# A change to a kernel

A Trainium2 kernel in raw Bass. Each change is traced through the code before it is run; then its result is given, and at the end why.

## The inputs

From the reference program:

~~~python
D_MODEL = 1024
BATCH = 1
SEQ = 1024
DEPTH = 1
DEC_BATCH = 1
DEC_SEQ = 512
PAST_LEN = 128
N_META = 16
GRID_W = 64
HEAD_DIM = 64
NA_HEADS = 8
NA_WIDTH = NA_HEADS * HEAD_DIM
NA_MAX_KH = 8
NA_KW = 16
DIFF_HEADS = 4
DIFF_WIDTH = DIFF_HEADS * 2 * HEAD_DIM
MIX_WIDTH = NA_WIDTH + DIFF_WIDTH
PROJ_WIDTH = 3 * NA_WIDTH + 3 * DIFF_WIDTH
Q_BLOCK = 128
ROPE_THETA = 10000.0
N_EXPERTS = 16
EC_CAPACITY_FACTOR = 2
D_FF_EXPERT = 2048
RMS_EPS = 1e-6
SUBLN_EPS = 1e-5
kernel_name = 'hymba_na_diffattn_ec_encoder'
_drawn_inputs = setup_inputs
def setup_inputs(seed: int = 0) -> dict:
    key = jax.random.key(seed)
    ks = jax.random.split(key, 20)
    f32 = jnp.float32
    nrm = lambda k, shape, s: jax.random.normal(k, shape, f32) * s
    return {
        'x_prompt': nrm(ks[0], (BATCH, SEQ, D_MODEL), 1.0),
        'x_sample': nrm(ks[1], (DEC_BATCH, DEC_SEQ, D_MODEL), 1.0),
        'meta_tokens': nrm(ks[2], (N_META, D_MODEL), 1.0),
        'norm_mix': 1.0 + nrm(ks[3], (DEPTH, D_MODEL), 0.01),
        'w_in': nrm(ks[4], (DEPTH, D_MODEL, PROJ_WIDTH), D_MODEL ** -0.5),
        'na_rpb': nrm(ks[5], (DEPTH, NA_HEADS, 2 * NA_MAX_KH - 1, 2 * NA_KW - 1), 0.02),
        'na_meta_bias': nrm(ks[6], (DEPTH, NA_HEADS, N_META), 0.02),
        'lambda_q1': nrm(ks[7], (DEPTH, HEAD_DIM), 0.1),
        'lambda_k1': nrm(ks[8], (DEPTH, HEAD_DIM), 0.1),
        'lambda_q2': nrm(ks[9], (DEPTH, HEAD_DIM), 0.1),
        'lambda_k2': nrm(ks[10], (DEPTH, HEAD_DIM), 0.1),
        'diff_subln': 1.0 + nrm(ks[11], (DEPTH, 2 * HEAD_DIM), 0.01),
        'w_out': nrm(ks[12], (DEPTH, MIX_WIDTH, D_MODEL), MIX_WIDTH ** -0.5),
        'norm_ffn': 1.0 + nrm(ks[13], (DEPTH, D_MODEL), 0.01),
        'w_router': nrm(ks[14], (DEPTH, D_MODEL, N_EXPERTS), D_MODEL ** -0.5),
        'w_gate': nrm(ks[15], (DEPTH, N_EXPERTS, D_MODEL, D_FF_EXPERT), D_MODEL ** -0.5),
        'w_up': nrm(ks[16], (DEPTH, N_EXPERTS, D_MODEL, D_FF_EXPERT), D_MODEL ** -0.5),
        'w_down': nrm(ks[17], (DEPTH, N_EXPERTS, D_FF_EXPERT, D_MODEL), D_FF_EXPERT ** -0.5),
        'final_norm': 1.0 + nrm(ks[18], (D_MODEL,), 0.01),
    }
def setup_inputs(seed=0):
    import zlib
    import numpy as np
    out = dict(_drawn_inputs(seed))
    spreads = {}
    factors = {'norm_mix': 4.65,
     'na_rpb': 8.0,
     'na_meta_bias': 8.0,
     'lambda_k1': 14.103,
     'lambda_q2': 5.126,
     'lambda_k2': 8.0,
     'diff_subln': 6.807,
     'norm_ffn': 4.663,
     'final_norm': 33.461,
     'lambda_q1': 4.076}
    for name, (base, spread) in spreads.items():
        noise = np.random.default_rng([zlib.crc32(name.encode()), seed]).standard_normal(out[name].shape)
        drawn = base * np.exp(spread * noise) if base else spread * noise
        out[name] = __import__('jax').numpy.asarray(drawn.astype(out[name].dtype))
    for name, factor in factors.items():
        out[name] = (out[name] * factor).astype(out[name].dtype)
    return out
~~~

## The kernel

This version passes the check below. Parts that the changes do not touch are left out, as marked.

~~~python
from contextlib import ExitStack
import numpy as np
import concourse.bass as bass
from concourse import mybir
f32 = mybir.dt.float32
f32r = mybir.dt.float32r
u32 = mybir.dt.uint32
ALU = mybir.AluOpType
ACT = mybir.ActivationFunctionType
AX = mybir.AxisListType
P = 128
D = 1024
KD = D // P
N_META = 16
GRID_W = 64
DH = 64
NA_HEADS = 8
N_PROMPT, N_SAMPLE = 1024, 512
N_REAL = N_PROMPT + N_SAMPLE
FULL = N_REAL // P
TAIL = 2 * N_META
NTOK = N_REAL + TAIL
NT = FULL + 1
PT = N_PROMPT // P
NA_W = 512
PROJ = 3072
UNITS = 4
N_EXP = 16
# ... lines 29 to 33 left out
KH, KW = 8, 16
# ... lines 35 to 39 left out
FCH = 256
# ... lines 41 to 44 left out
NRAW, NW = 4, 6
MIXR = 4
LEAD = 4
WIN, QW, QR = 32, 16, 8
# ... lines 49 to 53 left out
PADR = 8
BROWS = 16
VCH = 24
SLOT_DMAS = 2 * 5 + 3
CREDIT = 1
PART = (N_PROMPT + N_META) // 2
LANES = 80
ROUNDS_P = -(-CAP_P // 8)
ROUNDS_S = -(-CAP_S // 8)
EARLY = ROUNDS_P - ROUNDS_S
# ... lines 64 to 92 left out
def build(nc, x_all, w_in, w_out, w_router, w_gate, w_up, w_down, rpb, meta_bias, lambdas, vecs,
# ... lines 94 to 97 left out
    ROFF = 2 * KH - 1
    COFF = 2 * KW - 1
    FROWS = PADR + NA_HEADS * ROFF + PADR
    full_h = nc.dram_tensor("bias_full", (3, QW, FROWS, WIN), f32, kind="Internal")
    band_h = nc.dram_tensor("bias_band", (3, QW, NA_HEADS, BROWS, WIN), f32, kind="Internal")
    ctx = ExitStack()
    with ctx:
# ... lines 105 to 107 left out
        def at(name, shape, off, dt=f32):
# ... lines 109 to 132 left out
        nmax = R("nmax", [P, 2, 2])
# ... lines 134 to 170 left out
        v0 = R("v0", [P, NT, P])
# ... lines 172 to 181 left out
        vs = [v0, R("v1", [P, NT, P])]
        e_df = R("e_df", [P, 2, 2, N_PROMPT + N_META])
        et_df = R("et_df", [P, 2, 9 * P])
        nsm = R("nsm", [P, 2, NT * N_META])
        nmm = R("nmm", [P, 2, NT])
# ... lines 187 to 200 left out
        w_rt = R("w_rt", [P, KD, N_EXP])
# ... lines 202 to 213 left out
        h2T = R("h2T", [P, 2, KD, P])
        aff_all = R("aff_all", [N_EXP, NTOK])
        aff = R("aff", [LANES, N_SAMPLE + N_META])
        junk2 = R("junk2", [P, 2, D])
        lg_e = R("lg_e", [P, 2, N_EXP])
        lg_a = R("lg_a", [P, 2, N_EXP])
# ... lines 220 to 230 left out
        raw = R("raw", [P, NRAW, PIECE])
# ... lines 232 to 248 left out
        ps = ctx.enter_context(nc.psum_tensor("ps", [P, 8 * 512], f32))
        BANK = 512
# ... lines 251 to 280 left out
        mixs_d, mT_ready, mT_evac = sem("mixs_d"), sem("mT_ready"), sem("mT_evac")
# ... lines 282 to 288 left out
        affT_ready, affT_evac = sem("affT_ready"), sem("affT_evac")
        slots_ready, slotT_ready, idx_ready = sem("slots_ready"), sem("slotT_ready"), sem("idx_ready")
        flip_rows, rivals_done, rivals_ready = sem("flip_rows"), sem("rivals_done"), sem("rivals_ready")
        raw_in = [sem(f"raw_in{b}") for b in range(NRAW)]
        hi_done, lo_done = sem("hi_done"), sem("lo_done")
        idx_cp, gather_in = sem("idx_cp"), sem("gather_in")
# ... lines 295 to 316 left out
        CHUNKS = [(which, c) for which in range(3) for c in range(4)]
        NCH = len(CHUNKS)
        NA = na_steps()
        DFS = [diff_steps(u == UNITS - 1) for u in range(UNITS)]
        NS, DS = len(NA), len(DFS[0])
# ... lines 322 to 327 stand in the diff
            return NT * UNITS + NT * u + max(n - 1, 0)
        def stored_before(b, g):
            return (g - b) // MIXR + 1
        def last_store(T):
            return df_store(UNITS - 1, [n for n, x in enumerate(DFS[-1]) if x[0] == c_tile(T)][-1])
# ... lines 333 to 351 left out
        def exps(a, w):
            mid = KCOLS[0] + N_META
            return (slice(mid - N_META - w, mid), slice(mid, mid + N_META + w))[a]
# ... lines 355 to 357 left out
        def turned(row):
            return PT * 2 - 1 - row if row < PT * 2 else PT * 2 + FULL * 2 - 1 - row
# ... lines 360 to 372 left out
        def bcast(handle, off, dims):
            row = int(np.prod(handle.shape[1:]))
            return bass.AP(tensor=handle, offset=off, ap=[[row, handle.shape[0]]] + dims)
        @block.sync
        def _(sp):
# ... lines 378 to 406 left out
            for h, n, rows in FILLS:
                dst = bass.AP(tensor=h, offset=n * 1024, ap=[[1024, rows], [1, 1024]])
                sp.dma_start(dst, mask_fill[0:rows, :]).then_inc(fill_in, 16)
            load_x(5)
            def diagonal(ct, c, n, k0, off):
                src = bass.AP(tensor=rpb.tensor, offset=PADR * COFF + off, ap=[[0, n], [COFF, NA_HEADS * ROFF], [1, KW]])
                dst = bass.AP(tensor=full_h, offset=((ct * QW + c) * FROWS + PADR) * WIN + k0,
                              ap=[[FROWS * WIN + 1, n], [WIN, NA_HEADS * ROFF], [1, KW]])
                sp.dma_start(dst, src).then_inc(diag_in, 16)
            def edge(ct, c, n, k0):
                row0 = PADR - (n - 1)
                rows = NA_HEADS * ROFF + n - 1
                src = bass.AP(tensor=rpb.tensor, offset=row0 * COFF + KW - 1 - c, ap=[[COFF - 1, n], [COFF, rows], [1, KW]])
                dst = bass.AP(tensor=full_h, offset=((ct * QW + c) * FROWS + row0) * WIN + k0,
                              ap=[[(FROWS + 1) * WIN, n], [WIN, rows], [1, KW]])
                sp.dma_start(dst, src).then_inc(diag_in, 16)
# ... lines 423 to 435 left out
            src = bass.AP(tensor=full_h, offset=(PADR + 4) * WIN,
                          ap=[[FROWS * WIN, 3 * QW], [ROFF * WIN, NA_HEADS], [1, KH * WIN]])
            dst = bass.AP(tensor=band_h, offset=4 * WIN,
                          ap=[[NA_HEADS * BROWS * WIN, 3 * QW], [BROWS * WIN, NA_HEADS], [1, KH * WIN]])
            sp.dma_start(dst, src).then_inc(band_in, 16)
            load_x(11)
            load_x(12)
            def load_bias(i):
                u, ct, b = i // 3, i % 3, i % 2
                def piece(table, rows, at_col, r0, nr, row0, nrow):
                    for a in range(2):
                        h = 2 * u + a
                        first = PADR + h * ROFF if table is full_h else h * BROWS
                        src = bass.AP(tensor=table, offset=(ct * QW * rows + first + row0) * WIN,
                                      ap=[[WIN, nr], [rows * WIN, QW], [1, nrow * WIN]])
                        dst = bass.AP(tensor=bias, offset=(QW * r0 * 2 + b) * 2 * SLOT + a * (SLOT + N_META) + at_col,
                                      ap=[[4 * SLOT, nr * QW], [1, nrow * WIN]])
                        sp.dma_start(dst, src).then_inc(bias_in[b], 16)
# ... lines 454 to 462 left out
                for kind in range(3):
                    w = KCOLS[kind]
                    dst = bass.AP(tensor=bias, offset=b * 2 * SLOT + BOFF[kind] + w,
                                  ap=[[4 * SLOT, P], [SLOT - w, 2], [1, N_META]])
                    sp.dma_start(dst, meta_bias[2 * u:2 * u + 2, :].partition_broadcast(P)).then_inc(bias_in[b], 16)
            def swap_halves(u, c):
# ... lines 469 to 472 left out
                src = (qTs, kTs)[c // 4][u % 2]
                c0, c1 = QCOLS[c % 4]
                cols = slice(c0, c1)
                for q in range(4):
                    o = q ^ 1
                    sp.dma_start(swp[32 * q:32 * q + 32, 0:c1 - c0], src[32 * o:32 * o + 32, cols]).then_inc(swp_in, 16)
# ... lines 479 to 498 left out
            for u in range(UNITS):
                for s in range(NS + 2):
# ... lines 501 to 511 left out
                    if s >= 2:
# ... lines 513 to 518 left out
                        else:
                            dst = bass.AP(tensor=mix_d.tensor, offset=first_token(kind, block) * D + u * P,
                                          ap=[[GRID_W * D, QR], [D, QW], [1, P]])
                            sp.dma_start(dst, mix[:, g % MIXR, :]).then_inc(mix_out[g % MIXR], 16)
            def load_heads(T):
                b, rows, row = T % 2, c_rows(T), c_tile(T) * P
# ... lines 525 to 528 left out
                sp.dma_start(mixs[0:rows, b, :], mix_d[row:row + rows, :]).then_inc(mixs_in[b], 16)
            def load_residual(T):
                b, rows, row = T % 2, c_rows(T), c_tile(T) * P
                if T >= 2:
                    sp.wait_ge(x2_ready, T - 1)
                sp.dma_start(xr[0:rows, b, :], x_all[row:row + rows, :]).then_inc(xr_in[b], 16)
            for u in range(UNITS):
                if u == UNITS - 1:
                    sp.wait_ge(pj_ready, NCH * ITERS + CREDIT)
                    sp.dma_start(w_out_sb[:, :, :], w_out_v).then_inc(w_out_in, 16)
                    sp.dma_start(w_rt[:, :, :], w_router).then_inc(w_out_in, 16)
# ... lines 540 to 553 left out
            def c_stores(T):
                b, rows, row = T % 2, c_rows(T), c_tile(T) * P
                sp.wait_ge(x2_ready, T + 1)
                sp.dma_start(acc_d[row:row + rows, :], x2[0:rows, b, :]).then_inc(x2_out[b], 16)
                sp.wait_ge(xn2_ready, T + 1)
                sp.dma_start(h_d[row:row + rows, :], xn2[0:rows, b, :]).then_inc(xn2_out[b], 16)
# ... lines 560 to 562 left out
                load_heads(T)
            for T in range(NT):
                if T + 4 < NT:
                    load_heads(T + 4)
                if T + 2 < NT:
# ... lines 568 to 576 stand in the diff
                        src = (w_gate, w_up)[n % 2][one, :, c * FCH:(c + 1) * FCH].rearrange("o (k p) f -> p (o k) f", p=P)
                        dst = raw[:, n % NRAW, :].rearrange("p (k f) -> p k f", f=FCH)
                    else:
                        c = n - GU
# ... lines 581 to 586 stand in the diff
                sp.dma_start(xf[:, 2 * n:2 * n + 2, :],
                             acc_d[2 * n * P:(2 * n + 2) * P, :].rearrange("(t p) d -> p t d", p=P)).then_inc(xf_in[n], 16)
            with sp.Fori(0, PAIRS) as i:
                for b in range(2):
                    sp.wait_ge(y3, 2 * i + b + 1 + CREDIT)
                    sp.dma_start(y[bass.ds((2 * i + b) * P, P), :], yo[:, b, :]).then_inc(y_out[b], 16)
# ... lines 593 to 595 left out
        def _(act):
            own = Chain(act_own)
            def copy(out, in_, scale=1.0):
                return act.activation(out, in_, ACT.Copy, scale=scale)
            for started in (df_sq, affT_evac):
                act.sem_inc(started, CREDIT)
            act.wait_ge(lam_dot, 2)
            act.activation(lam_e[:, :], lam_s[:, :], ACT.Exp).then_inc(lam_exp, 1)
# ... lines 604 to 610 left out
            def h_part(t):
                b, rows = t % 2, x_rows(t)
                act.wait_ge(h_scaled, t + 1 + CREDIT)
                copy(hT_hi[:, :, t * P:t * P + rows], h_full[:, b, :, 0:rows]).then_inc(h_hi_done, 1)
            def split_wq(uu, j):
                act.wait_ge(w_qkv_in[j], 16 * (uu + 1))
                for h in range(2):
                    ks = slice(4 * h, 4 * h + 4)
                    copy(wq_hi[:, j, ks, :], wqkv[:, j, ks, :]).then_inc(wq_hi_done, 1)
            def evac(uu, n, bank):
# ... lines 621 to 625 left out
                if which == 2:
                    act.wait_ge(vt_ready, 4 * uu + c)
                    copy(vT[:, 0:c1 - c0], ps[:, off:off + c1 - c0]).then_inc(pj_evac, 1)
                elif which == 1 and uu < UNITS:
                    for r in range(6 * c, 6 * c + 6):
                        at_k = turned(r) * GRID_W
                        ins = copy(kTs[uu % 2][:, at_k:at_k + GRID_W],
                                   ps[:, off + (r - 6 * c) * GRID_W:off + (r - 6 * c + 1) * GRID_W])
                    if c == 3:
                        ins = copy(kTs[uu % 2][:, N_REAL:NTOK], ps[:, off + N_REAL - c0:off + NTOK - c0])
                    ins.then_inc(pj_evac, 1)
                elif which == 1:
                    copy(kTs[uu % 2][:, c0:c1], ps[:, off:off + c1 - c0]).then_inc(pj_evac, 1)
                elif uu >= UNITS:
                    copy(qTs[uu % 2][:, c0:c1], ps[:, off:off + c1 - c0], DH ** -0.5).then_inc(pj_evac, 1)
                else:
                    for kind in range(3):
                        r0, r1 = max(6 * c, QR * kind), min(6 * c + 6, QR * (kind + 1))
                        if r0 < r1:
                            src = ps[:, off + (r0 - 6 * c) * GRID_W:off + (r1 - 6 * c) * GRID_W]
                            dst = qTs[uu % 2][:, kind * QR * GRID_W:(kind + 1) * QR * GRID_W]
                            dst = dst.rearrange("p (b r k) -> p r b k", b=4, r=QR)
                            ins = copy(dst[:, r0 - QR * kind:r1 - QR * kind, :, :],
                                       src.rearrange("p (r b k) -> p r b k", b=4, k=QW), DH ** -0.5)
                    if c == 3:
                        ins = copy(qTs[uu % 2][:, N_REAL:NTOK], ps[:, off + N_REAL - c0:off + NTOK - c0], DH ** -0.5)
# ... lines 652 to 659 left out
            for n in range(NCH):
                if n + 5 < NT:
                    squares(n + 5)
                if n < NT - 4:
                    h_part(n + 3)
                if n == NT - 5:
# ... lines 666 to 668 left out
            for u in range(UNITS):
                for s in range(NS + 1):
# ... lines 671 to 678 left out
                    if s >= 1:
# ... lines 680 to 684 left out
                        if kind is not None:
                            w = KCOLS[kind]
                            copy(et_na[:, 0, 0:w], ps[:, 4 * BANK:4 * BANK + w]).then_inc(na_et_a, 1)
                    if s < NS:
                        ct, kind, block = NA[s]
                        rows, w = (TAIL, 0) if kind is None else (P, KCOLS[kind])
                        for a in range(2):
# ... lines 692 to 694 left out
                            act.activation(e_na[0:rows, exps(a, w)], e_na[0:rows, exps(a, w)], ACT.Exp,
                                           bias=nmax[0:rows, a, 0:1], scale=-1.0,
                                           accum_out=ssum[0:rows, s % 4, a:a + 1]).then_inc(na_e, 1)
            def split_wo(k):
                if k == 0:
                    act.wait_ge(w_out_in, 32)
                copy(wo_hi[:, k, :], w_out_sb[:, k, :]).then_inc(wo_hi_done, 1)
            for u in range(UNITS):
                last = u == UNITS - 1
                for s in range(DS + 3 + last):
                    if not last and 0 <= s - 1 < NCH:
                        evac(UNITS + u + 1, s - 1, 7)
                    if last and 4 <= s < 4 + KD:
# ... lines 708 to 712 left out
                    n = s - 3 - last
                    if 0 <= n < DS:
                        t, rows, keep, k0, kt = DFS[u][n]
                        act.wait_ge(df_mix, u * DS + n + 1 + CREDIT)
                        act.wait_ge(df_sq, u * DS + max(n - 1, 0) + CREDIT)
# ... lines 718 to 724 stand in the diff
                            act.wait_ge(df_t, u * DS + s - 1)
                        for c in range(2):
                            act.wait_ge(df_m, 2 * (u * DS + s) + c + 1)
# ... lines 728 to 734 stand in the diff
                        if n >= 2:
# ... lines 736 to 741 stand in the diff
                act.wait_ge(mT_ready, T + 1)
                if T >= 2:
                    act.wait_ge(o_ready, T - 1)
                for h in range(2):
                    k0 = h * KD // 2
                    src = ps[:, h * BANK:(h + 1) * BANK].rearrange("p (k r) -> p k r", r=P)
                    copy(mixT_hi[:, b, k0:k0 + KD // 2, 0:rows], src[:, :, 0:rows],
                         vec[:, 2 * KD + k0:2 * KD + k0 + 1]).then_inc(mixT_hi_done, 1)
# ... lines 750 to 760 stand in the diff
                if T >= 2:
                    act.wait_ge(rstd2_ready, T - 1)
                act.activation(junk2[0:rows, b, :], x2[0:rows, b, :], ACT.Square,
                               scale=D ** -0.5, accum_out=ms2[0:rows, b, :]).then_inc(ss2_ready, 1)
            def normed(T):
# ... lines 766 to 770 left out
                copy(xn2[0:rows, b, :], x2[0:rows, b, :], rstd[0:rows, b, :]).then_inc(xn2_ready, 1)
# ... lines 772 to 777 left out
            for T in range(NT):
                if T + 3 < NT:
                    mix_hi(T + 3)
                if T + 1 < NT:
                    normed(T + 1)
                softmax_rows(T)
                if T + 2 < NT:
                    squares2(T + 2)
            def split_hi(e, n):
                e, n = (e + 1, n - PIECES) if n >= PIECES else (e, n)
                act.wait_ge(raw_in[n % NRAW], 16 * (e * (PIECES // NRAW) + n // NRAW) + 16)
                freed(act, e, n)
                copy(w_hi[:, n % NW, :], raw[:, n % NRAW, :]).then_inc(hi_done, 1)
            def hidden_hi(e, m):
# ... lines 792 to 794 left out
                copy(hid[:, m, 0, :], hf[:, m % 2, :]).then_inc(hid_hi, 1)
            def xe_hi_part(turn):
                for k in range(KD):
                    act.wait_ge(xgT_ready, turn * (KD // 2) + k // 2 + 1)
                    off = (k // 2) * BANK + (k % 2) * SLOTS
                    copy(xe[:, k, 0, :], ps[:, off:off + SLOTS], vec[:, KD + k:KD + k + 1]).then_inc(xe_hi_done, 1)
            def result_rows(e, half):
# ... lines 802 to 804 left out
                copy(ye[:, 0, half * 512:(half + 1) * 512], ps[0:HS, 6 * BANK:7 * BANK],
                     gate_cur[:, 0:1]).then_inc(ye_a, 1)
            def expert(e, last):
                for m in range(NF):
# ... lines 809 to 811 left out
                    src = ps[:, 2 * (m % 2) * BANK:2 * (m % 2 + 1) * BANK].rearrange("p (j n) -> p j n", j=2)
                    copy(part[:, m % 2, :, :], src[:, :, SLOTS:2 * SLOTS]).then_inc(part_done, 1)
# ... lines 814 to 821 left out
                for d in range(KD):
                    i = KD * e + d
                    if not last or d < KD - LEAD:
                        split_hi(e, GU + d + LEAD)
                    if d == 4 and not last:
# ... lines 827 to 832 left out
                    copy(y_part[:, d % 2, :], ps[:, off:off + SLOTS]).then_inc(ypart_done, 1)
                result_rows(e, 1)
            act.sem_inc(ye_a, 1)
            act.wait_ge(o_ready, NT)
# ... lines 837 to 848 left out
        def _(dve):
# ... lines 850 to 853 left out
            dve.sem_inc(lo_done, NRAW)
# ... lines 855 to 874 left out
            def a_scale(t):
# ... lines 876 to 879 left out
                src = ps[:, 2 * b * BANK:(2 * b + 2) * BANK].rearrange("p (k r) -> p k r", r=P)
                dve.tensor_tensor(h_full[:, b, :, 0:rows], src[:, :, 0:rows],
                                  bcast(vec, 0, [[1, KD], [0, rows]]), ALU.mult).then_inc(h_scaled, 1)
            def h_rest(t):
                b, rows = t % 2, x_rows(t)
                dve.wait_ge(h_hi_done, t + 1)
                cols = slice(t * P, t * P + rows)
                dve.tensor_tensor(hT_lo[:, :, cols], h_full[:, b, :, 0:rows], hT_hi[:, :, cols].bitcast(f32),
                                  ALU.subtract).then_inc(h_ready, 1)
            def split_wq(uu, j):
                for h in range(2):
                    ks = slice(4 * h, 4 * h + 4)
# ... lines 892 to 894 left out
            def evac_v(uu, j):
# ... lines 896 to 900 left out
                src = ps[:, 5 * BANK:6 * BANK].rearrange("p (j n) -> p j n", n=P)
                ins = dve.tensor_copy(dst[:, 3 * j:3 * j + 3, :], src[:, 0:3, :])
                if j == 3:
                    ins = dve.tensor_copy(dst[0:TAIL, FULL, :], src[0:TAIL, 3, :])
# ... lines 905 to 956 left out
            for u in range(UNITS):
# ... lines 958 to 961 left out
                for s in range(NS + 2):
# ... lines 963 to 978 left out
                    if s < NS:
# ... lines 980 to 987 left out
                        for a in range(2):
                            c0 = a * SLOT + BOFF[k] + (KCOLS[0] if kind is None and a == 0 else 0)
                            dve.tensor_tensor_reduce(
# ... lines 991 to 993 left out
                                accum_out=nmax[0:rows, a, 0:1]).then_inc(na_sb, 1)
# ... lines 995 to 1018 left out
            for u in range(UNITS):
                last = u == UNITS - 1
                dve.wait_ge(df_ms, u + 1)
                for t0, nt, rows in ((0, FULL, P), (FULL, 1, TAIL)):
                    src = ps[0:rows, 0:2 * BANK].rearrange("p (c n) -> p c n", c=2)
                    own.mark(dve.tensor_scalar(nsm[0:rows, :, t0 * N_META:(t0 + nt) * N_META],
                                               src[:, :, t0 * N_META:(t0 + nt) * N_META], -1.0, None, ALU.mult))
                own.settle(dve)
                dve.sem_inc(df_msn, 1)
                for t0, nt, rows in ((0, FULL, P), (FULL, 1, TAIL)):
                    for c in range(2):
                        own.mark(dve.tensor_reduce(nmm[0:rows, c, t0:t0 + nt],
                                                   nsm[0:rows, c, t0 * N_META:(t0 + nt) * N_META]
                                                   .rearrange("p (t m) -> p t m", m=N_META), AX.X, ALU.min))
                own.settle(dve)
                for s in range(DS + 3 + last):
                    if not last and 0 <= s - 10 < 4:
# ... lines 1036 to 1050 left out
                    n = s - 2 - last
                    if 0 <= n < DS:
# ... lines 1053 to 1059 left out
                        bank = 6 + last
# ... lines 1061 to 1063 left out
                    if s < DS:
# ... lines 1065 to 1069 left out
                        for c in range(2):
                            dve.wait_ge(df_s, 2 * (u * DS + s) + c + 1)
                            dve.tensor_scalar(e_df[0:rows, s % 2, c, 0:kt * P],
                                              ps[0:rows, 2 * c * BANK:2 * c * BANK + kt * P], -1.0,
                                              nmm[0:rows, c, t:t + 1], ALU.mult, ALU.min,
                                              accum_out=nmax[0:rows, s % 2, c:c + 1]).then_inc(df_m, 1)
# ... lines 1076 to 1086 left out
                    if last and 5 <= s < 5 + KD:
# ... lines 1088 to 1092 left out
                    if not last and 0 <= s - 2 < ROPES:
                        rotate(u + 1, s - 2)
                    if last and s == DS:
                        dve.wait_ge(df_sq, u * DS + FIRST + 2 + CREDIT)
                        head_means(0, FIRST)
                        head_means(FULL, NT).then_inc(sub_ms, 1)
                    if last and s == DS + 1:
# ... lines 1100 to 1107 left out
            def mix_lo(T):
                b, rows = T % 2, c_rows(T)
                for h in range(2):
                    dve.wait_ge(mixT_hi_done, 2 * T + h + 1)
                    k0 = h * KD // 2
                    src = ps[:, h * BANK:(h + 1) * BANK].rearrange("p (k r) -> p k r", r=P)
                    ks = slice(k0, k0 + KD // 2)
                    dve.scalar_tensor_tensor(out=mixT_lo[:, b, ks, 0:rows], in0=src[:, :, 0:rows],
                                             scalar=vec[:, 2 * KD + k0:2 * KD + k0 + 1],
                                             in1=mixT_hi[:, b, ks, 0:rows].bitcast(f32),
                                             op0=ALU.mult, op1=ALU.subtract).then_inc(mT_evac, 1)
            def residual(T):
                b, rows = T % 2, c_rows(T)
                dve.wait_ge(o_ready, T + 1)
                dve.wait_ge(xr_in[b], 8 * (T - b) + 16)
                if T >= 2:
                    dve.wait_ge(x2_out[b], 8 * (T - b))
                    dve.wait_ge(xn2_ready, T - 1)
                off = (2 + 2 * b) * BANK
                dve.tensor_tensor(x2[0:rows, b, :], ps[0:rows, off:off + D], xr[0:rows, b, :],
                                  ALU.add).then_inc(x2_ready, 1)
# ... lines 1129 to 1141 stand in the diff
                own.settle(dve)
                dve.tensor_scalar(lg_a[0:rows, b, :], lg_e[0:rows, b, :], rec[0:rows, b, 0:1], None,
                                  ALU.mult).then_inc(lg_aff, 1)
            def best_eight(r, lanes):
                own.settle(dve)
                top = top_v[0:lanes, 8 * r:8 * r + 8]
                own.mark(dve.max(top, aff[0:lanes, :]))
                own.settle(dve)
                own.mark(dve.max_index(top_i[0:lanes, 8 * r:8 * r + 8], top, aff[0:lanes, :]))
                own.mark(dve.match_replace(aff[0:lanes, :], top, aff[0:lanes, :], -1.0))
            def prompt_rows():
                dve.wait_ge(affT_evac, 1 + PT + CREDIT)
                own.mark(dve.tensor_copy(aff[0:N_EXP, 0:N_META], aff_all[:, N_REAL:N_REAL + N_META]))
                own.mark(dve.tensor_copy(aff[0:N_EXP, N_META:PART], aff_all[:, 0:PART - N_META]))
                own.mark(dve.tensor_copy(aff[32:32 + N_EXP, 0:PART], aff_all[:, PART - N_META:N_PROMPT]))
            mix_lo(0)
            heads_scaled(2)
            mix_lo(1)
            heads_scaled(3)
# ... lines 1161 to 1167 stand in the diff
                softmax_rows(T)
                if T + 4 < NT:
# ... lines 1170 to 1181 stand in the diff
            for r in range(EARLY, ROUNDS_P):
                best_eight(r, LANES)
            own.settle(dve)
            S0 = 8 * EARLY
# ... lines 1186 to 1190 left out
            for p0, t0, cap, shift, meta0, dst, s0 in parts:
                lanes = slice(p0, p0 + N_EXP)
# ... lines 1193 to 1196 left out
            for p0, t0, cap, shift, meta0, dst, s0 in parts:
                lanes = slice(p0, p0 + N_EXP)
# ... lines 1199 to 1232 left out
            def split_lo(e, n):
                e, n = (e + 1, n - PIECES) if n >= PIECES else (e, n)
                dve.wait_ge(hi_done, PIECES * e + n + 1)
                dve.tensor_tensor(w_lo[:, n % NW, :], raw[:, n % NRAW, :], w_hi[:, n % NW, :].bitcast(f32),
# ... lines 1237 to 1254 left out
            def expert(e, last):
                dve.wait_ge(ye_a, 2 * e + 1)
                dve.wait_ge(ye_d, 2 * e + 1)
                dve.tensor_copy(gate_cur[:, :].rearrange("p (h o) -> p h o", o=1),
                                gateT[:, :, bass.ds(e, 1)]).then_inc(gate_cp, 1)
                for m in range(NF):
                    i = NF * e + m
                    dve.wait_ge(part_done, i + 1)
                    src = ps[:, 2 * (m % 2) * BANK:2 * (m % 2 + 1) * BANK].rearrange("p (j n) -> p j n", j=2)
                    dve.tensor_tensor(gusum[:, m % 2, :, :], src[:, :, 0:SLOTS], part[:, m % 2, :, :],
# ... lines 1265 to 1274 left out
                for d in range(KD):
                    i = KD * e + d
                    if not last or d < KD - LEAD + 1:
                        split_lo(e, GU + d + LEAD - 1)
                    if d == 4 and not last:
# ... lines 1280 to 1296 left out
            with dve.Fori(0, PAIRS) as i:
                for b in range(2):
                    dve.wait_ge(rstd3, 2 * i + b + 1 + CREDIT)
                    dve.wait_ge(y_out[b], 16 * i + CREDIT)
                    dve.scalar_tensor_tensor(out=yo[:, b, :], in0=xf[:, bass.ds(2 * i + b, 1), :].rearrange("p o d -> p (o d)"),
# ... lines 1302 to 1304 left out
        def _(pe):
# ... lines 1306 to 1345 left out
            for n in range(NCH):
                if n < NT - 4:
# ... lines 1348 to 1350 left out
                if n % 3 == 0:
                    pe.wait_ge(h_ready, min(n + 3, NT) if n < 9 else NT)
# ... lines 1353 to 1356 left out
            for u in range(UNITS):
# ... lines 1358 to 1380 left out
                def transposed(n):
# ... lines 1382 to 1384 left out
                    both = slice(mid - N_META, mid + N_META)
# ... lines 1386 to 1391 left out
                    for a in range(2):
                        first = (mid - N_META - w, mid + N_META)[a]
                        for j in range(w // P):
                            off = (4 + a) * BANK + j * P
                            pe.transpose(ps[:, off:off + P], e_na[:, first + j * P:first + (j + 1) * P], ident[:, :])
                    pe.transpose(ps[0:2 * N_META, 3 * BANK:3 * BANK + P], e_na[:, both], ident[:, :]).then_inc(na_t, 1)
                def weighted(n):
# ... lines 1399 to 1410 left out
                    if kind is not None:
                        chunks = key_chunks(kind, block)
                        for a in range(2):
                            f = slice(a * DH, a * DH + DH)
# ... lines 1415 to 1435 left out
            for u in range(UNITS):
                last = u == UNITS - 1
                qT, kT = qTs[u % 2], kTs[u % 2]
                def scores(s):
                    t, rows, keep, k0, kt = DFS[u][s]
                    for c in range(2):
# ... lines 1442 to 1445 left out
                        f = slice(c * DH, c * DH + DH)
# ... lines 1447 to 1456 left out
                for t in range(NT):
                    rows = P if t < FULL else TAIL
                    for c in range(2):
                        f = slice(c * DH, c * DH + DH)
# ... lines 1461 to 1467 left out
                if not last:
# ... lines 1469 to 1471 left out
                if not last:
                    project(UNITS + u + 1, 0, 1, 7, 1)
                for s in range(1, DS + 1 + last):
                    if s < DS:
                        scores(s)
                    if not last and s < NCH:
                        project(UNITS + u + 1, s, 0, 7, 1)
                    if s - 1 < DS:
# ... lines 1480 to 1482 left out
                        pe.wait_ge(v_evac, 4 * (u + UNITS + 1) + (0 if last else min(max(s - 9, 0), 4)) + CREDIT)
# ... lines 1484 to 1486 left out
                        if not last or n == 0:
# ... lines 1488 to 1495 left out
                    if not last and s < NCH:
                        project(UNITS + u + 1, s, 1, 7, 1)
                    n = s - 1 - last
                    if 0 <= n < DS:
# ... lines 1500 to 1503 left out
                        if last:
# ... lines 1505 to 1507 left out
                        bank = 6 + last
# ... lines 1509 to 1514 left out
                    if not last and 0 <= s - 9 < 4:
# ... lines 1516 to 1518 left out
            def heads_to_columns(T):
                b, rows = T % 2, c_rows(T)
                pe.wait_ge(mixs_d, T + 1)
                if T >= 1:
                    pe.wait_ge(mT_evac, 2 * T)
# ... lines 1524 to 1528 left out
            def project_out(T, n, half):
                b, rows = T % 2, c_rows(T)
                if n == 0 and half == 0:
                    pe.wait_ge(mT_evac, 2 * T + 2)
                    if T >= 2:
                        pe.wait_ge(x2_ready, T - 1)
                off = (2 + 2 * b + n) * BANK
                for k in range(4 * half, 4 * half + 4):
                    for j, (x, w) in enumerate(((mixT_hi, wo_hi), (mixT_hi, wo_lo), (mixT_lo, wo_hi))):
                        ins = pe.matmul(ps[0:rows, off:off + 512], x[:, b, k, 0:rows], w[:, k, n * 512:(n + 1) * 512],
                                        start=(k == 0 and j == 0), stop=(k == KD - 1 and j == 2))
                if n == 1 and half == 1:
                    ins.then_inc(o_ready, 1)
            def h2_to_columns(T):
                b, rows = T % 2, c_rows(T)
# ... lines 1544 to 1561 stand in the diff
                b, rows = T % 2, c_rows(T)
# ... lines 1563 to 1573 stand in the diff
                for q in range(4):
# ... lines 1575 to 1581 stand in the diff
                    heads_to_columns(T + 3)
                quarter(T + 2, 1)
# ... lines 1584 to 1590 stand in the diff
            rest = CAP_P - HS
            for hh, r0, m in ((0, rest, HS), (1, 0, rest)):
                for n in range(2):
                    off = BANK + (2 * hh + n) * N_EXP
                    pe.transpose(ps[0:m, off:off + N_EXP], rivals[:, n, r0:r0 + m], ident[0:N_EXP, 0:N_EXP])
# ... lines 1596 to 1606 left out
            def gathered_to_columns(turn):
                pe.wait_ge(gather_in, 32 * (turn + 1))
# ... lines 1609 to 1614 left out
            def three(out, cols, slot, x, first, last):
                pe.matmul(out, w_hi[:, slot, cols], x.rearrange("p h n -> p (h n)"), start=first, stop=False)
                return pe.matmul(out[:, 0:SLOTS], w_lo[:, slot, cols], x[:, 0, :], start=False, stop=last)
            def expert(e, last):
                pe.wait_ge(xe_lo_done, KD * (e + 1))
                for m in range(NF):
                    i = NF * e + m
                    pe.wait_ge(sum_done, i + CREDIT)
                    for j in range(2):
                        n = 2 * (m // 2) + j
                        if m % 2 == 0:
                            pe.wait_ge(lo_done, PIECES * e + n + 1 + NRAW)
                        bank = 2 * (m % 2) + j
                        for k in range(KD):
                            c0 = k * FCH + (m % 2) * P
                            ins = three(ps[:, bank * BANK:bank * BANK + 2 * SLOTS], slice(c0, c0 + P), n % NW,
                                        xe[:, k, :, :], k == 0, k == KD - 1)
                    ins.then_inc(gu_ready, 1)
                for d in range(KD):
# ... lines 1634 to 1636 left out
                    pe.wait_ge(lo_done, PIECES * e + n + 1 + NRAW)
                    bank = 4 + d % 2
                    for m in range(NF):
                        if d == 0 and m >= NF - 5:
                            pe.wait_ge(hid_lo, NF * e + m + 1)
                        ins = three(ps[:, bank * BANK:bank * BANK + 2 * SLOTS], slice(m * P, (m + 1) * P), n % NW,
                                    hid[:, m, :, :], m == 0, m == NF - 1)
                    ins.then_inc(dn_ready, 1)
                    if d == 3 and not last:
# ... lines 1646 to 1664 left out
        def _(pool):
# ... lines 1666 to 1670 left out
            def stats(i, bs, rows, ready, src, eps_in, done):
                for b in bs:
                    pool.wait_ge(ready, 2 * i + b + 1)
                    apart(pool)
                    pool.tensor_scalar(src[0:rows, b, :], src[0:rows, b, :], RMS_EPS, None, ALU.add).then_inc(eps_in, 1)
                    pool.wait_ge(eps_in, 2 * i + b + 1)
                    rsqrt(rstd[0:rows, b, :], src[0:rows, b, :], half_neg[0:rows, 0:1]).then_inc(done, 1)
            with pool.Fori(0, PAIRS) as i:
# ... lines 1679 to 1685 left out
            head_rstd(FULL, NT)
# ... lines 1687 to 1689 left out
            for T in range(NT):
# ... lines 1691 to 1696 left out
            def gather(turn):
                pool.tensor_copy(idx_gather[:, :].rearrange("p (h o) -> p h o", o=1),
                                 idxT[:, :, bass.ds(turn, 1)]).then_inc(idx_cp, 1)
                pool.wait_ge(idx_cp, turn + 1)
                apart(pool)
                for hh in range(2):
                    pool.indirect_dma_start(
                        out=xg[:, hh, :], out_offset=None, in_=h_d,
                        in_offset=bass.IndirectOffsetOnAxis(ap=idx_gather[:, hh:hh + 1], axis=0)).then_inc(gather_in, 16)
            def scatter(e):
                pool.tensor_copy(idx_scatter[:, :].rearrange("p (h o) -> p h o", o=1),
                                 idxT[:, :, bass.ds(e, 1)]).then_inc(idx_sc, 1)
                pool.wait_ge(idx_sc, e + 1)
                for hh, done in ((0, ye_a), (1, ye_d)):
                    pool.wait_ge(done, 2 * (e + 1) + 1)
                    apart(pool)
                    pool.indirect_dma_start(
                        out=acc_d, out_offset=bass.IndirectOffsetOnAxis(ap=idx_scatter[:, hh:hh + 1], axis=0),
# ... lines 1715 to 1719 left out
            with pool.Fori(0, N_EXP - 1) as e:
# ... lines 1721 to 1724 left out
            with pool.Fori(0, PAIRS) as i:
# ... lines 1726 to 1768 left out
~~~

## The check

Each version is built for the chip and then run in the instruction-level simulator with its race detector on. The run must end, and the outputs must be finite and agree with the reference within bounds. A version can fail by a data race, a semaphore race, a deadlock, NaN or inf, wrong values, a read of memory that it has not written, or a refusal by the build. The simulator fills memory that was never written with NaN and refuses most reads of bytes that still belong to an earlier tile.

## Change 1, to the kernel above

~~~diff
--- before.py
+++ after.py
@@ -322,6 +322,8 @@
         ITERS = 2 * UNITS
         OCOL = P
         ROPES = 8
+        def rbank(T):
+            return 0 if T == NT - 2 else 6
         def na_store(u, n):
             return NT * u + n
         def df_store(u, n):
@@ -568,9 +570,10 @@
                     load_residual(T + 2)
                 c_stores(T)
             sp.wait_ge(wo_lo_done, KD)
-            with sp.Fori(0, N_EXP) as e:
-                one = bass.ds(e, 1)
+            def load_expert(e, one, first):
                 for n in range(PIECES):
+                    if first and n == NRAW:
+                        sp.wait_ge(gather_in, 32)
                     sp.wait_ge(lo_done, PIECES * e + n + 1)
                     if n < GU:
                         c = n // 2
@@ -581,6 +584,9 @@
                         src = w_down[one, :, c * P:(c + 1) * P].rearrange("o (m p) n -> p (o m) n", p=P)
                         dst = raw[:, n % NRAW, :].rearrange("p (m n) -> p m n", n=P)
                     sp.dma_start(dst, src).then_inc(raw_in[n % NRAW], 16)
+            load_expert(0, slice(0, 1), True)
+            with sp.Fori(1, N_EXP) as e:
+                load_expert(e, bass.ds(e, 1), False)
             sp.wait_ge(added, N_EXP + 1)
             sp.dma_start(g_fin[:, :], final_norm.partition_broadcast(P)).then_inc(g_in, 16)
             for n in range(PAIRS):
@@ -718,7 +724,7 @@
                         apart(act)
                         act.activation(e_sq[0:keep, n % 2, :], mix[0:keep, df_store(u, n) % MIXR, :], ACT.Square,
                                        accum_out=ms_d[0:keep, t, u:u + 1]).then_inc(df_sq, 1)
-                    if s < DS:
+                    def scores_exp():
                         t, rows, keep, k0, kt = DFS[u][s]
                         w = kt * P + N_META
                         if s >= 2:
@@ -728,7 +734,7 @@
                             act.activation(e_df[0:rows, s % 2, c, 0:w], e_df[0:rows, s % 2, c, 0:w],
                                            ACT.Exp, bias=nmax[0:rows, s % 2, c:c + 1], scale=-1.0,
                                            accum_out=ssum[0:rows, s % 4, c:c + 1]).then_inc(df_e, 1)
-                    if 0 <= s - 1 < DS:
+                    def weights_to_rows():
                         n = s - 1
                         t, rows, keep, k0, kt = DFS[u][n]
                         act.wait_ge(df_t, u * DS + n + 1)
@@ -736,6 +742,12 @@
                             act.wait_ge(df_o, u * DS + n - 1)
                         copy(et_df[:, n % 2, 0:4 * P].rearrange("p (j r) -> p j r", r=P)[:, :, 0:rows],
                              ps[:, 4 * BANK:5 * BANK].rearrange("p (j r) -> p j r", r=P)[:, :, 0:rows]).then_inc(df_et_a, 1)
+                    if last and s < DS:
+                        scores_exp()
+                    if 0 <= s - 1 < DS:
+                        weights_to_rows()
+                    if not last and s < DS:
+                        scores_exp()
             act.wait_ge(df_sq, DS * UNITS + CREDIT)
             def mix_hi(T):
                 b, rows = T % 2, c_rows(T)
@@ -750,11 +762,11 @@
             def softmax_rows(T):
                 b, rows, row = T % 2, c_rows(T), c_tile(T) * P
                 act.wait_ge(lg_max, T + 1)
-                act.activation(lg_e[0:rows, b, :], ps[0:rows, 6 * BANK:6 * BANK + N_EXP], ACT.Exp,
+                act.activation(lg_e[0:rows, b, :], ps[0:rows, rbank(T) * BANK:rbank(T) * BANK + N_EXP], ACT.Exp,
                                bias=nmax[0:rows, b, 0:1], accum_out=ssum[0:rows, b, 0:1]).then_inc(lg_exp, 1)
                 act.wait_ge(affT_ready, T + 1)
-                copy(aff_all[:, row:row + rows],
-                     ps[0:N_EXP, 6 * BANK + 128:6 * BANK + 128 + rows]).then_inc(affT_evac, 1)
+                off = rbank(T) * BANK + 128
+                copy(aff_all[:, row:row + rows], ps[0:N_EXP, off:off + rows]).then_inc(affT_evac, 1)
             def squares2(T):
                 b, rows = T % 2, c_rows(T)
                 act.wait_ge(x2_ready, T + 1)
@@ -1129,13 +1141,13 @@
             def h2_columns(T):
                 b, rows = T % 2, c_rows(T)
                 dve.wait_ge(h2_ready, T + 1 + CREDIT)
-                src = ps[:, 6 * BANK:8 * BANK].rearrange("p (k r) -> p k r", r=P)
+                src = ps[:, rbank(T) * BANK:(rbank(T) + 2) * BANK].rearrange("p (k r) -> p k r", r=P)
                 dve.tensor_tensor(h2T[:, b, :, 0:rows], src[:, :, 0:rows],
                                   bcast(vec, KD, [[1, KD], [0, rows]]), ALU.mult).then_inc(h2_evac, 1)
             def softmax_rows(T):
                 b, rows = T % 2, c_rows(T)
                 dve.wait_ge(lg_ready, T + 1)
-                dve.tensor_reduce(nmax[0:rows, b, 0:1], ps[0:rows, 6 * BANK:6 * BANK + N_EXP], AX.X, ALU.max,
+                dve.tensor_reduce(nmax[0:rows, b, 0:1], ps[0:rows, rbank(T) * BANK:rbank(T) * BANK + N_EXP], AX.X, ALU.max,
                                   negate=True).then_inc(lg_max, 1)
                 dve.wait_ge(lg_exp, T + 1)
                 own.mark(dve.reciprocal(rec[0:rows, b, 0:1], ssum[0:rows, b, 0:1]))
@@ -1161,7 +1173,7 @@
             residual(0)
             mix_lo(2)
             residual(1)
-            for T in range(NT):
+            for T in range(NT - 2):
                 h2_columns(T)
                 if T + 3 < NT:
                     mix_lo(T + 3)
@@ -1170,12 +1182,18 @@
                     heads_scaled(T + 4)
                 if T == PT + 1:
                     prompt_rows()
-                if PT + 1 <= T < NT - 2:
-                    first = (T - PT - 1) * EARLY // 2
-                    for r in range(first, first + EARLY // 2):
+                    for r in range(EARLY - 4):
                         best_eight(r, 48)
-                if T + 2 < NT:
-                    residual(T + 2)
+                if T == NT - 3:
+                    for r in range(EARLY - 4, EARLY - 2):
+                        best_eight(r, 48)
+                    h2_columns(NT - 2)
+                residual(T + 2)
+            best_eight(EARLY - 2, 48)
+            softmax_rows(NT - 2)
+            h2_columns(NT - 1)
+            best_eight(EARLY - 1, 48)
+            softmax_rows(NT - 1)
             dve.wait_ge(affT_evac, NT + CREDIT)
             own.mark(dve.tensor_copy(aff[64:64 + N_EXP, 0:N_META], aff_all[:, N_REAL + N_META:NTOK]))
             own.mark(dve.tensor_copy(aff[64:64 + N_EXP, N_META:N_META + N_SAMPLE], aff_all[:, N_PROMPT:N_REAL]))
@@ -1544,18 +1562,22 @@
                 if T == 0:
                     pe.wait_ge(df_mix, DS * UNITS + CREDIT)
                 pe.wait_ge(xn2_ready, T + 1)
-                pe.wait_ge(affT_evac, T + CREDIT)
+                if T == NT - 2:
+                    pe.wait_ge(mT_evac, 2 * NT)
+                else:
+                    pe.wait_ge(affT_evac, min(T, NT - 2) + CREDIT)
                 if rows < P:
                     apart(pe)
                 for k in range(KD):
-                    off = 6 * BANK + k * P
+                    off = rbank(T) * BANK + k * P
                     ins = pe.transpose(ps[:, off:off + rows], xn2[0:rows, b, k * P:(k + 1) * P], ident[0:rows, 0:rows])
                 ins.then_inc(h2_ready, 1)
             def logits(T):
                 b, rows = T % 2, c_rows(T)
                 pe.wait_ge(h2_evac, T + 1)
+                off = rbank(T) * BANK
                 for k in range(KD):
-                    ins = pe.matmul(ps[0:rows, 6 * BANK:6 * BANK + N_EXP], h2T[:, b, k, 0:rows], w_rt[:, k, :],
+                    ins = pe.matmul(ps[0:rows, off:off + N_EXP], h2T[:, b, k, 0:rows], w_rt[:, k, :],
                                     start=(k == 0), stop=(k == KD - 1))
                 ins.then_inc(lg_ready, 1)
             def affinities_to_columns(T):
@@ -1563,11 +1585,11 @@
                 pe.wait_ge(lg_aff, T + 1)
                 if rows < P:
                     apart(pe)
-                pe.transpose(ps[0:N_EXP, 6 * BANK + 128:6 * BANK + 128 + rows], lg_a[0:rows, b, :],
+                off = rbank(T) * BANK + 128
+                pe.transpose(ps[0:N_EXP, off:off + rows], lg_a[0:rows, b, :],
                              ident[0:rows, 0:rows]).then_inc(affT_ready, 1)
             def quarter(T, q):
-                if T < NT:
-                    project_out(T, q // 2, q % 2)
+                project_out(T, q // 2, q % 2)
             heads_to_columns(0)
             heads_to_columns(1)
             for T in range(2):
@@ -1575,7 +1597,7 @@
                     quarter(T, q)
                 if T == 0:
                     heads_to_columns(2)
-            for T in range(NT):
+            for T in range(NT - 2):
                 h2_to_columns(T)
                 quarter(T + 2, 0)
                 if T + 3 < NT:
@@ -1584,7 +1606,14 @@
                 logits(T)
                 quarter(T + 2, 2)
                 affinities_to_columns(T)
+                if T == NT - 3:
+                    h2_to_columns(NT - 2)
                 quarter(T + 2, 3)
+            logits(NT - 2)
+            h2_to_columns(NT - 1)
+            affinities_to_columns(NT - 2)
+            logits(NT - 1)
+            affinities_to_columns(NT - 1)
             pe.sem_inc(dn_ready, KD)
             pe.wait_ge(slots_ready, 1)
             pe.wait_ge(flip_rows, 16)
~~~

### Trace

1. The diff, hunk by hunk.
 - `rbank(T)` is 0 for T = NT - 2 and 6 otherwise.
 - SP: the expert-0 loads leave the loop. A new `gather_in` wait of 32 comes before piece 4, and `Fori` starts at 1.
 - ACT: in units other than the last, `weights_to_rows` (`df_t`, `df_o`, `df_et_a`, bank 4) precedes `scores_exp` (`df_m`, `df_e`, `e_df`, `ssum`).
 - ACT and DVE: the router reads of PSUM follow `rbank`.
 - DVE: the tile loop stops at NT - 2, with a hand-written tail. The `best_eight` rounds are redistributed.
 - PE: `h2_to_columns`, `logits` and `affinities_to_columns` use `rbank`. The wait for T = 11 becomes `mT_evac`, and the wait for T = 12 becomes `min(T, NT - 2)`. The loop is shortened with a tail, and `quarter` loses its guard.

2. Constants. FULL = 12, NT = 13, PT = 8, so NT - 2 = 11. Tile 11 uses banks 0 and 1, and tile 12 uses banks 6 and 7. The output projection uses banks `(2 + 2 * b + n)`, which are 2 to 5. `mix_hi` and `mix_lo` read banks 0 and 1.

3. Does anything still use banks 0 and 1 when tile 11 transposes into them? PE waits `mT_evac, 2 * NT` = 26. `mix_lo` increments twice per tile, so 26 means all thirteen are done. Each waits for `mixT_hi_done`, which covers the ACT reads as well. The last `heads_to_columns` is T = 12, issued in trip 9 and so before trip 10 on the same PE queue. The Trainium skill (TensorE) states that matmuls start and complete in program order. `mix_lo(12)` sits in DVE trip 9, so the value is reached. The banks are free.

4. Bank traffic within tile 11. `logits(11)` writes bank 0 after `h2_evac` 12, when DVE has read both banks. DVE reduces after `lg_ready` 12, ACT reads after `lg_max` 12, and the transpose to column 128 waits for `lg_aff` 12, which follows `lg_exp`. ACT copies after `affT_ready` 12. Each handover of bank 0 has its semaphore.

5. Tile 12 in banks 6 and 7. The wait is `min(12, 11) + 1` = 12. With one credit that is eleven evacuations, tiles 0 to 10. Tile 10 is the last user of bank 6 before tile 12, and tile 11 does not touch it. ACT or DVE may be reading bank 0 while PE writes 6 and 7, which are different banks.

6. Do the two-deep SBUF buffers lose a guard where tile 11 no longer waits for `affT_evac`?
 - `h2T[:, 1]` was read by `logits(9)`. DVE overwrites it after the `h2_ready` of tile 11, which PE issues after `logits(10)`.
 - `lg_a[:, 1]` was read by the transpose of tile 9. `softmax_rows(11)` waits `lg_ready` 12, later on the PE queue.
 - `lg_a[:, 0]` was read by the transpose of tile 10, and `lg_ready` 13 is later.
 - `nmax` was used by ACT two tiles back, which DVE has waited for through `lg_exp`; ACT rewrites `lg_e` and `ssum` after `lg_max` 12, which DVE raises after its own reads of them.
 - None is left open.

7. Deadlock in trip 10. PE runs `h2_to_columns(10)`, quarters 0 to 2 of tile 12, logits and affinities of 10, `h2_to_columns(11)`, then quarter 3.
 - `xn2_ready` 12 comes from `normed(11)`, issued by ACT at the start of its trip 10. It depends on `squares2(11)` of trip 9 and `residual(11)` of DVE trip 9, fed by `o_ready` 12 from PE trip 9.
 - DVE then runs `h2_columns(10)`, `softmax_rows(10)`, two rounds, `h2_columns(11)` (its PE producer comes earlier) and `residual(12)`, which needs `o_ready` 13 from quarter 3.
 - ACT's `squares2(12)` waits for that residual, and PE does not need it before quarter 3. There is no cycle.

8. The tail. PE: `logits(11)`, `h2_to_columns(12)`, affinities 11, logits 12, affinities 12.
 - `xn2_ready` 13 needs `normed(12)`, which ACT issues before `softmax_rows(11)`.
 - DVE: round 6, softmax 11, `h2_columns(12)`, round 7, softmax 12. Softmax 11 needs `lg_ready` 12 and ACT's `lg_exp` 12, neither of which needs later DVE work.
 - `lg_aff` 12 then releases PE. Both ends reach 13 tiles.
 - The internal waits of `normed` are left out.

9. The rounds. Two choices per token over 16 experts give 130 of 1040 prompt tokens and 66 of 528 sample tokens, hence 17 and 9 rounds, EARLY 8. The capacity line itself is left out. Trip 9 runs 0 to 3, trip 10 runs 4 and 5, then come 6 and 7, then 8 to 16. Each runs once and in order. `prompt_rows` still comes first, and the copy into partitions 64 up still follows the `affT_evac` wait for all tiles. `S0` keeps its meaning. `residual(T + 2)` and `quarter(T + 2, ...)` reach at most 12, so the dropped guards lose nothing.

10. Does the later PE work reuse banks 0 or 1 too early? PE waits for `slots_ready` first. DVE slot work follows `affT_evac, NT + CREDIT`, so ACT's read of tile 11 is done.

11. The ACT swap. At step s, `weights_to_rows` waits `df_t` = u*DS + s, the transposes of step s - 1. PE issues these after `scores(s)`, and they need exp(s - 1), which ACT issued one step earlier. Could PE or DVE need exp(s) first? DVE's score pass for s needs `df_s` but not exp(s), and weighted(s - 1) needs the bank 4 copy, so nothing earlier needs exp(s). The projection evacuation stays at the front of the step. At s = 0 only exp runs; at s = DS only the copy.

12. Formerly `df_et_a` of s - 1 also implied exp(s). Does a printed consumer use that? `e_df` slot s % 2 is released by `df_t`, which follows exp(s) through the transposes. `ssum` for n is read by DVE behind `df_e` of n, and `nmax` for n by the exps of n themselves. The DVE waits are partly left out, but the natural orderings run through `df_e`, `df_t` or `df_o` of the same n.

13. The SP loads. Pieces 0 to 3 go at once on the NRAW = 4 credit; piece 4 waits for gather 0. Would a split need piece 4 before that gather? ACT's last split of an expert is `GU + 7 + LEAD` = PIECES + 3 and DVE's is PIECES + 2, so entry to an expert presumes pieces 0 to 3 on ACT and 0 to 2 on DVE. The prologue should need no piece 4. No DMA of SP that routing could need stands after this wait in the printed lines.

14. The value 32. Gather 0 issues two DMAs of 16, and the skill's DMA page states that only the full count means landed. Turn 1 reuses `xg`, which PE reads after its own wait of 32, so its increments cannot fill an incomplete 32. `Fori(1, N_EXP)` continues `PIECES * e + n + 1` without a gap, and the slot cycle is unchanged.

15. Weighing. The riskiest new access is tile 11 transposing into banks 0 and 1 beside the mixing columns, and `pe.wait_ge(mT_evac, 2 * NT)` closes it. The remaining doubt is in left-out waits: `normed`, the expert prologue, and the DVE side of the swap. No fault was found, so the forecast is that the version passes.

Verdict before the run: it passes the check (chance of passing: 88 in 100).

### Result

The version passed the check. It also gave the right result on a Trainium2 chip.

## Why change 1 passed

A near version deadlocked:

~~~text
DeadlockException: Deadlock detected!
simulate(): machine quiescent with 58 timeline(s) still parked — deadlock:
  core 0 I-1068: parked on SemWait { wait: SyncWait { sync_type: semaphore, id: 210, ant_name: Some("gather_in"), wait_mode: sem_ge_imm, wait_value: Some(32), wait_reg: None }, receive_overhead_ns: 0 }
  core 0 I-19684: parked on SemWait { wait: SyncWait { sync_type: semaphore, id: 196, ant_name: Some("affT_evac"), wait_mode: sem_ge_imm, wait_value: Some(13), wait_reg: None }, receive_overhead_ns: 29 }
~~~

From that version to this one:

~~~diff
--- before.py
+++ after.py
@@ -725,5 +725,5 @@
                         act.activation(e_sq[0:keep, n % 2, :], mix[0:keep, df_store(u, n) % MIXR, :], ACT.Square,
                                        accum_out=ms_d[0:keep, t, u:u + 1]).then_inc(df_sq, 1)
-                    if s < DS:
+                    def scores_exp():
                         t, rows, keep, k0, kt = DFS[u][s]
                         w = kt * P + N_META
@@ -735,5 +735,5 @@
                                            ACT.Exp, bias=nmax[0:rows, s % 2, c:c + 1], scale=-1.0,
                                            accum_out=ssum[0:rows, s % 4, c:c + 1]).then_inc(df_e, 1)
-                    if 0 <= s - 1 < DS:
+                    def weights_to_rows():
                         n = s - 1
                         t, rows, keep, k0, kt = DFS[u][n]
@@ -743,4 +743,10 @@
                         copy(et_df[:, n % 2, 0:4 * P].rearrange("p (j r) -> p j r", r=P)[:, :, 0:rows],
                              ps[:, 4 * BANK:5 * BANK].rearrange("p (j r) -> p j r", r=P)[:, :, 0:rows]).then_inc(df_et_a, 1)
+                    if last and s < DS:
+                        scores_exp()
+                    if 0 <= s - 1 < DS:
+                        weights_to_rows()
+                    if not last and s < DS:
+                        scores_exp()
             act.wait_ge(df_sq, DS * UNITS + CREDIT)
             def mix_hi(T):
@@ -1560,5 +1566,5 @@
                     pe.wait_ge(mT_evac, 2 * NT)
                 else:
-                    pe.wait_ge(affT_evac, T + CREDIT)
+                    pe.wait_ge(affT_evac, min(T, NT - 2) + CREDIT)
                 if rows < P:
                     apart(pe)
~~~

The easiest place to break is the tail on PE, where the issue order is `logits(NT - 2)`, `h2_to_columns(NT - 1)`, `affinities_to_columns(NT - 2)`. Tile 12's transposes are queued before the transpose that raises `affT_ready` for tile 11. ACT cannot evacuate tile 11 until then, so while PE stands at tile 12's wait, `affT_evac` can hold at most the credit plus tiles 0 to 10: 1 + 11 = 12. The wait `min(T, NT - 2) + CREDIT` is min(12, 11) + 1 = 12, which is reachable. It is also sufficient: tile 10 is the last user of bank 6, since `rbank(11)` is 0.

The near version had `T + CREDIT`, which is 13 for T = 12. Its message shows a park on `affT_evac` with value 13. Other printed waits on that semaphore ask for 10 (`prompt_rows`) or 14 (`NT + CREDIT`), and tile 11 waits on `mT_evac`, so 13 picks out this line. PE was waiting for an evacuation whose producer stood behind it on its own queue. The park on `gather_in` at 32 is likely a consequence: routing never finishes, so no gather runs.

The deciding rule comes from the code: a wait may not need an increment that depends on a later instruction of the same queue. The near version also lacked the ACT reordering. A version with only that difference was not run. The full version ran correctly on a chip.

The trace in hindsight. Steps 5 and 8 decided it. Step 5 recounts to min(12, 11) + 1 = 12, eleven evacuations, and step 8 gives the PE order in which tile 11's affinities follow tile 12's transposes. The trace never joined the two to say that 13 would hang, though both facts are there. Step 9 took the capacities from a guess, as its line is left out. Steps 7 and 8 leaned on `normed`, step 12 on left-out DVE waits, and step 13 on the expert prologue. The pass settles that none of these deadlocked or raced in the simulator, and the chip run gave the right result.

To carry over. When one tile's first stage is hoisted above the previous tile's last stage on the same engine queue, recount each wait of the hoisted stage: the value must be reachable from what was issued earlier, and still cover the last user of the bank.
